# Two-layer modulated transformer trunk with mixed attention and routed experts

A Trainium2 kernel in Tile, and a series of changes to it. Each change is traced through the code, then its result is given.

The kernel runs two layers over a 256 by 1024 residual `X` held in SBUF: a mixer (`even_mixer` or `odd_mixer`), `out_proj`, then `moe`, followed by a final norm. Large weights stream by DMA into the 12 slots of `ring`, matmuls write four PSUM tags with two banks each, and the vector and scalar engines evacuate the banks and compute the softmax rows. The modulation vectors come from 12 chunks per layer: `fill` pops entries of `fills`, loads two slots of `ada_w` and calls `ada_step`, which serves `MOD[l, v]` or the shared gate tiles `GATE[2]` and `GATE[5]`. `fill` calls are spread through the mixers so that this work overlaps with attention. Dependencies tracked from tile accesses in code order place all semaphores, so each read sees the last write that precedes it in the code.

## The inputs

The reference program's inputs, by name, type and shape:

~~~text
x: float32 [1, 256, 1024]
c: float32 [1, 1024]
rel_table: float32 [32, 8]
router_w: float32 [1024, 16]
router_b: float32 [16]
final_norm: float32 [1024]
norm_mix: float32 [2, 1024]
norm_ffn: float32 [2, 1024]
ada_w: float32 [2, 1024, 6144]
ada_b: float32 [2, 6144]
moe_w_gate: float32 [2, 16, 1024, 512]
moe_w_up: float32 [2, 16, 1024, 512]
moe_w_down: float32 [2, 16, 512, 1024]
ev_w_in: float32 [1, 1024, 2840]
ev_w_out: float32 [1, 1024, 1024]
nsa_pos_k: float32 [1, 32, 64]
nsa_pos_v: float32 [1, 32, 64]
nsa_ck_w1: float32 [1, 2048, 256]
nsa_ck_w2: float32 [1, 256, 64]
nsa_cv_w1: float32 [1, 2048, 256]
nsa_cv_w2: float32 [1, 256, 64]
od_w_in: float32 [1, 1024, 1216]
od_w_out: float32 [1, 1024, 1024]
mla_q_norm: float32 [1, 256]
mla_kv_norm: float32 [1, 128]
mla_w_q_up: float32 [1, 256, 768]
mla_w_kv_up: float32 [1, 128, 1024]
swa_sinks: float32 [1, 8]
~~~

## The kernel

This version passes the check below. Parts that the changes do not touch are left out, as marked.

~~~python
import math
from contextlib import ExitStack
import numpy as np
import concourse.bass as bass
import concourse.tile as tile
from concourse import mybir
from concourse._compat import with_exitstack
F32 = mybir.dt.float32
I32 = mybir.dt.int32
AF = mybir.ActivationFunctionType
ALU = mybir.AluOpType
AX = mybir.AxisListType
ET = mybir.EngineType
PSUM = bass.MemoryType.PSUM
DRAM = bass.MemoryType.DRAM
S, D, P = 256, 1024, 128
NE, DE = 16, 512
CAP = 64
NEG = -1e30
EPS = 1e-6
RING = 12
def shape_constants():
    f = np.float32
    def bucket(d):
        d = np.maximum(d, 0)
        lp = 16 + (np.log(np.maximum(d, 1).astype(f) / f(16)) / f(math.log(64.0)) * f(16)).astype(np.int32)
        return np.where(d < 16, d, np.minimum(lp, 31))
    def indicator(dist):
        out = np.zeros((33, dist.size), f)
        out[bucket(dist), np.arange(dist.size)] = 1.0
        out[:, dist < 0] = 0.0
        out[32, dist < 0] = 1.0
        return out
    rev = indicator(255 - np.arange(384))
    fwd = indicator(np.arange(512) - 271)
    onehot = np.concatenate([rev, fwd], axis=1)
    i = np.arange(P)
    ident = np.eye(P, dtype=f)
    flip = np.ascontiguousarray(ident[::-1])
    swap = ident[(i + 64) % P]
    rot = np.zeros((P, P), f)
    for o in range(P):
        blk, r = o // 64 * 64, o % 64
        if r < 32:
            rot[blk + r + 32, o] = -1.0
        else:
            rot[blk + r - 32, o] = 1.0
    tri = (i[:, None] < i[None, :]).astype(f)
    caus = np.where(i[:, None] >= i[None, :], 0.0, NEG).astype(f)
    ind8 = (i[:, None] // 16 == np.arange(8)[None, :]).astype(f)
    cnt = np.zeros((S, 2, 32), f)
    for v, win in enumerate((512, 128)):
        b = bucket(np.arange(win))
        for t in range(S):
            cnt[t, v] = np.bincount(b[t + 1:win], minlength=32) if t + 1 < win else 0
    cnt = cnt.reshape(2, P, 64).transpose(1, 0, 2).reshape(P, 128)
    inv = (f(10000.0) ** (-np.arange(0, 64, 2, dtype=f) / f(64))).astype(f)
    ang = (np.arange(S, dtype=f)[:, None] * inv[None, :]).astype(f)
    cos = np.tile(np.cos(ang).T, (4, 1)).astype(f)
    sin = np.tile(np.sin(ang).T, (4, 1)).astype(f)
    iota = np.tile(np.arange(256, dtype=f)[None], (P, 1))
    rank = np.tile(np.concatenate([16 - np.arange(16), 4 - np.arange(4)]).astype(f)[None], (P, 1))
    late = np.ones((P, 2), f)
    late[:31, 0] = 0.0
    sets = [[("ident", ident), ("tri", tri), ("iota", iota), ("rank", rank)],
            [("flip", flip), ("swap", swap), ("ind8", ind8), ("late", late), ("cnt", cnt)],
            [("rot", rot), ("caus", caus), ("cos", cos), ("sin", sin), ("cnt1", cnt)]]
    where, at = {}, 0
    for i, parts in enumerate(sets):
        base = at
        for name, a in parts:
            where[name] = (i, at - base, a.shape[1])
            at += a.shape[1]
        where[i] = (base, at)
    return np.concatenate([a for parts in sets for _, a in parts], axis=1).astype(f), onehot, where
_CONST, _ONEHOT, _WHERE = shape_constants()
@with_exitstack
def trunk(ctx, tc, ins, out):
    nc = tc.nc
    mm, vec, act, pool, sp = nc.tensor.matmul, nc.vector, nc.scalar, nc.gpsimd, nc.sync
    cp = ctx.enter_context(tc.tile_pool(name="cp", bufs=1))
    ring = ctx.enter_context(tc.tile_pool(name="ring", bufs=RING))
    big = ctx.enter_context(tc.tile_pool(name="big", bufs=1))
    hp = ctx.enter_context(tc.tile_pool(name="hp", bufs=2))
    wk = ctx.enter_context(tc.tile_pool(name="wk", bufs=2))
    w4 = ctx.enter_context(tc.tile_pool(name="w4", bufs=4))
    ps = ctx.enter_context(tc.tile_pool(name="ps", bufs=2, space=PSUM))
    dr = ctx.enter_context(tc.tile_pool(name="dr", bufs=1, space=DRAM))
    def scope(name, bufs):
        return tc.tile_pool(name=name, bufs=bufs)
    def bank(tag, shape, name=None):
        t = ps.tile([P, 512], F32, tag=tag, name=name or tag)
        n = 1
        for s in shape[1:]:
            n *= s
        v = t[:shape[0], :n]
        if len(shape) == 3:
            v = v.rearrange("p (a b) -> p a b", b=shape[2])
        elif len(shape) == 4:
            v = v.rearrange("p (a b c) -> p a b c", b=shape[2], c=shape[3])
        return v
    def slot(n_k, n):
        t = ring.tile([P, 2048], F32, tag="w", name="slot")
        return t[:, :n_k * n].rearrange("p (k f) -> p k f", k=n_k)
    class Rows:
        def __init__(self, tiles):
            self.rows = [t[:, k, :] for t, n in tiles for k in range(n)]
        def __getitem__(self, k):
            return self.rows[k]
    def load_k8(src):
        v = src.rearrange("(p k) f -> p k f", k=8)
        tiles = []
        for h in range(2):
            t = slot(4, src.shape[1])
            sp.dma_start(t, v[:, 4 * h:4 * h + 4, :])
            tiles.append((t, 4))
        return Rows(tiles)
    def load_chunks(parts, n, per):
        tiles = []
        for c0 in range(0, n, per):
            t = slot(per, 2048 // per)
            parts(t, c0)
            tiles.append((t, per))
        return Rows(tiles)
    def load_rows(src, per=2):
        v = src.rearrange("(i r) n -> r i n", r=P)
        return load_chunks(lambda t, c: sp.dma_start(t, v[:, c:c + per, :]), src.shape[0] // P, per)
    def load_pair_rows(src):
        def parts(t, c):
            for a in range(2):
                v = src[256 * a:256 * a + 256].rearrange("(p d) n -> d p n", d=64)
                sp.dma_start(t[64 * a:64 * a + 64], v[:, c:c + 2, :])
        return load_chunks(parts, 4, 2)
    flip_flop = [0]
    def evac(o, i, scale=None):
        flip_flop[0] ^= 1
        if flip_flop[0]:
            if scale is None:
                act.copy(o, i)
            else:
                act.activation(o, i, AF.Copy, scale=scale)
        elif scale is None:
            vec.tensor_copy(o, i)
        else:
            vec.tensor_scalar(o, i, scale, None, ALU.mult)
    X = big.tile([P, 2, D], F32, name="X")
    cT = cp.tile([P, 8], F32, name="cT")
    act.dma_start(cT, ins["c"].rearrange("b (p k) -> p (b k)", k=8))
    KT = {}
    def load_const(i, pool_):
        a, b = _WHERE[i]
        KT[i] = pool_.tile([P, b - a], F32, name=f"K{i}")
        act.dma_start(KT[i], ins["k_const"][:, a:b])
    def const(name):
        i, a, n = _WHERE[name]
        return KT[i][:, a:a + n]
    load_const(0, cp)
    act.dma_start(X, ins["x"].rearrange("b (t p) d -> p (b t) d", p=P))
    ident = const("ident")
    TAB = cp.tile([33, 8], F32, name="TAB")
    vec.memset(TAB, NEG)
    act.dma_start(TAB[:32], ins["rel_table"])
    TABB = cp.tile([P, 32, 8], F32, name="TABB")
    act.dma_start(TABB.rearrange("p b h -> p (b h)"),
                  ins["rel_table"].rearrange("b h -> (b h)").unsqueeze(0).to_broadcast([P, 256]))
    RB = cp.tile([P, 16], F32, name="RB")
    act.dma_start(RB, ins["router_b"].unsqueeze(0).to_broadcast([P, 16]))
    SINK = cp.tile([P, 8], F32, name="SINK")
    act.dma_start(SINK, ins["swa_sinks"].to_broadcast([P, 8]))
    ADB = cp.tile([24, 512], F32, name="ADB")
    act.dma_start(ADB, ins["ada_b"].rearrange("l (n f) -> (l n) f", f=512))
    RW = cp.tile([P, 8, 16], F32, name="RW")
    act.dma_start(RW, ins["router_w"].rearrange("(p k) e -> p k e", k=8))
    NRM = cp.tile([P, 4, 8], F32, name="NRM")
    act.dma_start(NRM[:, 0:2], ins["norm_mix"].rearrange("l (p k) -> p l k", k=8))
    act.dma_start(NRM[:, 2:4], ins["norm_ffn"].rearrange("l (p k) -> p l k", k=8))
    ONES = cp.tile([P, P], F32, name="ONES")
    vec.memset(ONES, 1.0)
    csil = cp.tile([P, 8, 32], F32, name="csil")
    vec.memset(csil, 0.0)
    act.activation(csil[:, :, 0], cT, AF.Silu)
    def ada_chunk(layer, n, W):
        b = bank("mm", [P, 512])
        for k in range(8):
            g = (k % 4) * 32
            mm(b[g:g + 32], csil[:, k, :], W[k], start=k < 4, stop=k >= 5)
            if k == 4:
                r = layer * 12 + n
                mm(b[0:1], ident[0:24, r:r + 1], ADB, start=False, stop=True)
        t = wk.tile([P, 512], F32, tag="adac", name="adac")
        act.copy(t, b)
        return t
    MOD = {(l, v): cp.tile([P, 8], F32, name=f"mod{l}{v}") for l in range(2) for v in (0, 1, 3, 4)}
    GATE = {v: big.tile([P, D], F32, name=f"GATE{v}") for v in (2, 5)}
    def ada_load(layer, n):
        return load_k8(ins["ada_w"][layer][:, n * 512:(n + 1) * 512])
    def ada_step(layer, n, W):
        v, half = divmod(n, 2)
        t = ada_chunk(layer, n, W)
        if v in GATE:
            b = bank("tp", [P, 512])
# ... lines 202 to 209 left out
        if v in (0, 3):
            vec.tensor_copy(MOD[layer, v][sl], b)
        else:
            vec.scalar_tensor_tensor(MOD[layer, v][sl], b, 1.0, NRM[sl, (v // 3) * 2 + layer, :], ALU.add, ALU.mult)
    fills = []
    def fill(n=1):
        for _ in range(n):
            if fills:
                layer, c = fills.pop(0)
                ada_step(layer, c, ada_load(layer, c))
    BM = cp.tile([P, 8, 256], F32, name="BM")
    def bias_setup(BC):
        OH = slot(1, 896)[:33, 0, :]
        act.dma_start(OH, ins["k_onehot"])
        b = bank("sc", [8, 384])
        mm(b, TAB, OH[:, :384], start=True, stop=True)
        hk = slot(8, 256)
        line = hk[0:8, 0:2, :].rearrange("p a b -> p (a b)")[:, 0:384]
        vec.tensor_copy(line, b)
        scr = dr.tile([8, 384], F32, name="scr")
        act.dma_start(scr, line)
        act.dma_start(hk, bass.AP(scr.tensor, 0, [[1, P], [384, 8], [1, 256]]))
        for i in range(4):
            bb = bank("sc", [P, 2, 256])
            mm(bb, const("flip"), hk[:, 2 * i:2 * i + 2, :], start=True, stop=True)
            evac(BM[:, 2 * i:2 * i + 2, :], bb)
        vec.memset(BC, NEG)
        for t in range(2):
            bb = bank("sc", [P, 16, 8])
            for n in range(15):
                at = 384 + 271 - 31 - 16 * n + 128 * t
                mm(bb[:, n, :], OH[:, at:at + P], TAB, start=True, stop=True)
            vec.tensor_copy(BC[:, t, :, :, 0:15].rearrange("p g k n -> p k g n"),
                            bb[:, 0:15, :].rearrange("p n (k g) -> p k g n", k=2))
    def pad_table(pool_, cnt, t, name):
        cnt = cnt[:, t, :]
        neg = w4.tile([P, 32], F32, name="pneg", tag="pneg")
        vec.tensor_scalar(neg, cnt, 0.0, NEG, ALU.is_equal, ALU.mult)
        tn = pool_.tile([P, 8, 32], F32, name=name)
        vec.tensor_tensor(tn, TABB.rearrange("p b h -> p h b"), neg.unsqueeze(1).to_broadcast([P, 8, 32]), ALU.add)
        pm = pool_.tile([P, 8], F32, name=name + "m")
        vec.tensor_reduce(pm, tn, AX.X, ALU.max)
        return tn, pm, cnt
    def rstd(src, n, junk):
        ss = w4.tile([P, 1], F32, tag="ss", name="ss")
        act.activation(junk, src, AF.Square, accum_out=ss)
        r = w4.tile([P, 1], F32, tag="rs", name="rs")
        vec.tensor_scalar(r, ss, 1.0 / n, EPS, ALU.mult, ALU.add)
        act.activation(r, r, AF.Sqrt)
        vec.reciprocal(r, r)
        return r
    def norm_transpose(layer, v):
        sh, fa = MOD[layer, v], MOD[layer, v + 1]
        HT = hp.tile([P, 8, S], F32, name="HT", tag="HT")
        XN = big.tile([P, 2, D], F32, name="XN", tag="XN")
        for t in range(2):
            r = rstd(X[:, t, :], D, XN[:, t, :])
            vec.tensor_scalar(XN[:, t, :], X[:, t, :], r, None, ALU.mult)
        xk = XN.rearrange("p t (m k) -> p t k m", k=8)
        for k2 in range(4):
            b = bank("tp", [P, 2, 256])
            for kk in range(2):
                for t in range(2):
                    nc.tensor.transpose(b[:, kk, t * P:(t + 1) * P], xk[:, t, 2 * k2 + kk, :], ident)
            for kk in range(2):
                k = 2 * k2 + kk
                if kk == 0:
                    vec.tensor_scalar(HT[:, k, :], b[:, kk, :], fa[:, k:k + 1], sh[:, k:k + 1], ALU.mult, ALU.add)
                else:
                    act.activation(HT[:, k, :], b[:, kk, :], AF.Identity, bias=sh[:, k:k + 1], scale=fa[:, k:k + 1])
        return XN, HT
    def proj_t(HT, W, cols, tag="mm"):
        b = bank(tag, [P, S])
        for k in range(8):
            if isinstance(cols, int):
                mm(b, W[k][:, cols:cols + P], HT[:, k, :], start=k == 0, stop=k == 7)
            else:
                for i, c0 in enumerate(cols):
                    mm(b[64 * i:64 * i + 64], W[k][:, c0:c0 + 64], HT[:, k, :], start=k == 0, stop=k == 7)
        return b
    def proj_r(HT, W, c0, n, t, tag="mm"):
        b = bank(tag, [P, n])
        for k in range(8):
            mm(b, HT[:, k, t * P:(t + 1) * P], W[k][:, c0:c0 + n], start=k == 0, stop=k == 7)
        return b
    def block_diag(big, name, n):
        t = big.tile([P, n, 2, S], F32, name="bd" + name, tag=name)
        pool.memset(t[0:64, :, 1, :], 0.0)
        pool.memset(t[64:128, :, 0, :], 0.0)
        return t
    def to_block_diag(dst, b):
        vec.tensor_copy(dst[0:64, 0, :], b[0:64])
        act.copy(dst[64:128, 1, :], b[64:128])
    def softmax_rows(scores, heads, t, bias, mx, S_t):
        n = P * (t + 1)
        for a, h in enumerate(heads):
            bs = bias(h)
            vec.tensor_tensor_reduce(out=S_t[:, a, :n], in0=scores[:, a, :n], in1=bs[:, 256 - n:256], scale=1.0,
                                     scalar=-3.0e38, op0=ALU.add, op1=ALU.max, accum_out=mx[:, h:h + 1])
    def attend(wk, pairs, score, bias, values, o_pairs, pads=None, weight=None, o_start=True, o_stop=True):
        for i, heads in enumerate(pairs):
            PT = wk.tile([P, 2, 384], F32, tag="PT", name="PT")
            for t in range(2):
                n = P * (t + 1)
                sc = bank("sc", [P, 2, n])
                score(i, t, sc)
                S_t = wk.tile([P, 2, S], F32, tag="St", name="St")
                mx = w4.tile([P, 8], F32, tag="mx", name="mx")
                softmax_rows(sc, heads, t, bias, mx, S_t)
                h0, st = heads[0], heads[1] - heads[0]
                hs = slice(h0, heads[1] + 1, st)
                nm = w4.tile([P, 8], F32, tag="nm", name="nm")
                if pads is not None:
                    pads[t]["max"](mx, hs)
                vec.tensor_scalar(nm[:, hs], mx[:, hs], -1.0, None, ALU.mult)
                l = w4.tile([P, 8], F32, tag="l", name="l")
                for a, h in enumerate(heads):
                    act.activation(S_t[:, a, :n], S_t[:, a, :n], AF.Exp, bias=nm[:, h:h + 1], accum_out=l[:, h:h + 1])
                if pads is not None:
                    pads[t]["sum"](l, nm, hs, heads)
                r = w4.tile([P, 8], F32, tag="r", name="r")
                vec.reciprocal(r[:, hs], l[:, hs])
                if weight is not None:
                    vec.tensor_tensor(r[:, hs], r[:, hs], weight(t)[:, hs], ALU.mult)
                for a, h in enumerate(heads):
                    vec.tensor_scalar(S_t[:, a, :n], S_t[:, a, :n], r[:, h:h + 1], None, ALU.mult)
                tp = bank("tp", [P, 2, n])
                for a in range(2):
                    for kb in range(t + 1):
                        nc.tensor.transpose(tp[:, a, kb * P:(kb + 1) * P], S_t[:, a, kb * P:(kb + 1) * P], ident)
                if t == 0:
                    evac(PT[:, :, 0:P], tp)
                else:
                    evac(PT[:, :, P:3 * P], tp)
            for a in range(2):
                mm(o_pairs(i, a)[:, 0:256], values(i, a, 0), PT[:, a, 0:256], start=o_start, stop=False,
                   skip_group_check=True)
            for a in range(2):
                mm(o_pairs(i, a)[:, 128:256], values(i, a, 1), PT[:, a, 256:384], start=False, stop=o_stop,
                   skip_group_check=True)
    def out_proj(OT, wA, wB):
        gate = GATE[2]
        for t in range(2):
            for half in range(2):
                b = bank("mm", [P, 512])
                for k in range(8):
                    W = wA if k < 4 else wB
                    mm(b, OT[:, k, t * P:(t + 1) * P], W[k % 4][:, half * 512:half * 512 + 512], start=k == 0, stop=k == 7)
                sl = slice(half * 512, half * 512 + 512)
                tmp = wk.tile([P, 512], F32, tag="tmp", name="tmp")
                vec.tensor_tensor(tmp, b, gate[:, sl], ALU.mult)
                vec.tensor_tensor(X[:, t, sl], X[:, t, sl], tmp, ALU.add)
    @with_exitstack
    def even_mixer(ctx, big, BC, OT, HT):
        cp = big
        w_in = ins["ev_w_in"][0]
        Wc = load_k8(w_in[:, 512:1024])
        W1 = [load_rows(ins[nm][0], 8) for nm in ("nsa_ck_w1", "nsa_cv_w1")]
        W2 = cp.tile([P, 2, 2, 64], F32, name="W2")
        POS = cp.tile([P, 2, 16], F32, name="POS")
        pr = cp.tile([16, 2, P], F32, name="pr")
        for i, (a, b) in enumerate((("nsa_ck_w2", "nsa_pos_k"), ("nsa_cv_w2", "nsa_pos_v"))):
            act.dma_start(W2[:, i], ins[a][0].rearrange("(f p) d -> p f d", p=P))
            act.dma_start(pr[:, i], ins[b][0].rearrange("(m l) d -> m (l d)", l=2))
        for i in range(2):
            b = bank("tp", [P, 16])
            nc.tensor.transpose(b, pr[:, i, :], ident[:16, :16])
            vec.tensor_copy(POS[:, i], b)
        VC = cp.tile([P, 4, 2, 64], F32, name="VC")
        KC = cp.tile([P, 32], F32, name="KC")
        with scope("evw", 2) as wk:
            b1 = bank("o", [P, 256], name="cmp1")
            for i in range(2):
                b = proj_t(HT, Wc, 128 * i)
                t1 = wk.tile([P, 272], F32, tag="kct", name="kct")
# ... lines 385 to 388 left out
                xb = wk.tile([P, 2, 288], F32, tag="xb", name="xb", bufs=1)
# ... lines 390 to 394 left out
                xp = wk.tile([P, 16, 2, 16], F32, tag="xp", name="xp")
# ... lines 396 to 402 left out
            h1 = wk.tile([96, 256], F32, tag="h1", name="h1", bufs=1)
            pool.memset(h1, 0.0)
            for i in range(2):
                sl = slice(64 * i, 64 * i + 32)
                src = b1[sl]
                g1 = wk.tile([96, 256], F32, tag="g1", name="g1", bufs=1)
# ... lines 409 to 414 left out
            h1t = wk.tile([P, 2, 5, 32], F32, tag="h1t", name="h1t", bufs=1)
# ... lines 416 to 422 left out
            for kv in range(2):
                for f in range(2):
                    mm(b[64 * kv:64 * kv + 64, 16 * kv:16 * kv + 16], W2[:, 0, f, :], h1t[:, f, 0, 16 * kv:16 * kv + 16],
                       start=f == 0, stop=f == 1)
            for kv in range(2):
                vec.tensor_copy(KC[64 * kv:64 * kv + 64, 16 * kv:16 * kv + 16], b[64 * kv:64 * kv + 64, 16 * kv:16 * kv + 16])
            b = bank("tp", [P, 64])
            for f in range(2):
                mm(b, h1t[:, f, 1:5, :].rearrange("p r n -> p (r n)"), W2[:, 1, f, :], start=f == 0, stop=f == 1)
            vec.tensor_tensor(VC.rearrange("p a b d -> p (a b) d"), b.unsqueeze(1).to_broadcast([P, 8, 64]),
                              const("ind8").unsqueeze(2).to_broadcast([P, 8, 64]), ALU.mult)
        fill(1)
        Wq = load_k8(w_in[:, 0:512])
        Ww = load_k8(w_in[:, 1024:1304])
        KS = block_diag(big, "KS", 2)
        VS = big.tile([P, 2, 2, P], F32, name="VS")
        to_block_diag(KS[:, 0], proj_t(HT, Wc, 256))
        for t in range(2):
            evac(VS[:, 0, t, :], proj_r(HT, Wc, 384, P, t))
        QA = big.tile([P, 4, S], F32, name="QA")
        for p_ in range(4):
            evac(QA[:, p_, :], proj_t(HT, Wq, [64 * p_, 256 + 64 * p_]), scale=0.125)
        fill(1)
        to_block_diag(KS[:, 1], proj_t(HT, Ww, 0))
        GT = cp.tile([P, 2, 24], F32, name="GT")
        for t in range(2):
            b = proj_r(HT, Ww, 128, 152, t)
            evac(VS[:, 1, t, :], b[:, 0:P])
            act.activation(GT[:, t, :], b[:, P:152], AF.Tanh, scale=0.5)
        vec.tensor_scalar(GT, GT, 0.5, 0.5, ALU.mult, ALU.add)
        gates = GT.rearrange("p t (h b) -> p t b h", b=3)
        at = ctx.enter_context(scope("at", 2))
        PC = big.tile([P, 2, P], F32, name="PC")
        for t in range(2):
            b = bank("sc", [P, 8, 16])
            for p_ in range(4):
                mm(b[:, 2 * p_:2 * p_ + 2, :].rearrange("p a n -> p (a n)"), QA[:, p_, t * P:(t + 1) * P], KC,
                   start=True, stop=True)
            s = at.tile([P, 8, 16], F32, tag="scc", name="scc")
            vec.tensor_tensor(s, b, BC[:, t].rearrange("p g k n -> p (g k) n"), ALU.add)
            mx = w4.tile([P, 8], F32, tag="mx", name="mx")
            vec.tensor_reduce(mx, s, AX.X, ALU.max)
            vec.tensor_tensor(s, s, mx.unsqueeze(2).to_broadcast([P, 8, 16]), ALU.subtract)
            act.activation(s, s, AF.Exp)
            l = w4.tile([P, 8], F32, tag="l", name="l")
            vec.tensor_reduce(l, s, AX.X, ALU.add)
            r = w4.tile([P, 8], F32, tag="r", name="r")
# ... lines 470 to 479 left out
        def pad_ops(t):
            tn, pm, cnt = pad[t]
            def fmax(mx, hs):
                vec.tensor_tensor(mx[:, hs], mx[:, hs], pm[:, hs], ALU.max)
            def fsum(l, nm, hs, heads):
                e = w4.tile([P, 2, 32], F32, tag="pade", name="pade")
                ps_ = w4.tile([P, 2], F32, tag="pads", name="pads")
                for a, h in enumerate(heads):
                    act.activation(e[:, a, :], tn[:, h, :], AF.Exp, bias=nm[:, h:h + 1])
                vec.tensor_tensor(e, e, cnt.unsqueeze(1).to_broadcast([P, 2, 32]), ALU.mult)
                vec.tensor_reduce(ps_, e, AX.X, ALU.add)
                vec.tensor_tensor(l[:, hs], l[:, hs], ps_, ALU.add)
            return {"max": fmax, "sum": fsum}
        bias = lambda h: BM[:, h, :]
        o_bank = {}
        def head_pairs(i, a):
            return o_bank[i][64 * a:64 * a + 64]
        for i in range(4):
            o_bank[i] = bank("o", [P, 256])
            mm(o_bank[i], VC[:, i].rearrange("p a d -> p (a d)"), PC.rearrange("p t q -> p (t q)"), start=True, stop=False,
               skip_group_check=True)
            pr = [(i, i + 4)]
            for br in range(2):
                def score(_, t, sc, br=br, i=i):
                    mm(sc, QA[:, i, t * P:(t + 1) * P], KS[:, br, :, 0:P * (t + 1)], start=True, stop=True)
                attend(at, pr, score, bias, lambda _, a, kb, br=br: VS[:, br, kb, 64 * a:64 * a + 64],
                       lambda _, a, i=i: o_bank[i][64 * a:64 * a + 64],
                       pads=[pad_ops(0), pad_ops(1)] if br else None,
                       weight=lambda t, br=br: gates[:, t, 1 + br, :], o_start=False, o_stop=br == 1)
            evac(OT[:, i, :], o_bank[i])
            fill(1)
        Wqb = load_k8(w_in[:, 1304:1816])
        Wkb = load_k8(w_in[:, 1816:2328])
        Wvb = load_k8(w_in[:, 2328:2840])
        KB = block_diag(hp, "HT", 4)
        QB = big.tile([P, 4, S], F32, name="QB")
        VB = big.tile([P, 2, 512], F32, name="VB")
        for i in range(4):
            evac(QB[:, i, :], proj_t(HT, Wqb, 128 * i), scale=0.125)
        for i in range(4):
            to_block_diag(KB[:, i], proj_t(HT, Wkb, 128 * i))
        fill(2)
        for t in range(2):
            evac(VB[:, t, :], proj_r(HT, Wvb, 0, 512, t))
        for i in range(4):
            ob = bank("o", [P, 256])
            def score(_, t, sc, i=i):
                mm(sc, QB[:, i, t * P:(t + 1) * P], KB[:, i, :, 0:P * (t + 1)], start=True, stop=True)
            attend(at, [(2 * i, 2 * i + 1)], score, bias,
                   lambda _, a, kb, i=i: VB[:, kb, 128 * i + 64 * a:128 * i + 64 * a + 64],
                   lambda _, a, ob=ob: ob[64 * a:64 * a + 64])
            evac(OT[:, 4 + i, :], ob)
            fill(1)
    def moe(cp, wk, layer):
        sh, fa, gate = MOD[layer, 3], MOD[layer, 4], GATE[5]
        XN, HT = norm_transpose(layer, 3)
        lg = bank("sc", [P, 2, 16])
        for t in range(2):
            for k in range(8):
                mm(lg[:, t, :], HT[:, k, t * P:(t + 1) * P], RW[:, k, :], start=k == 0, stop=k == 7)
        A_ = cp.tile([P, 2, 16], F32, tag="aff", name="aff")
        act.activation(A_, lg, AF.Sigmoid)
        Bi = cp.tile([P, 2, 4, 4], F32, tag="biased", name="biased")
        B16 = Bi.rearrange("p t g e -> p t (g e)")
        vec.tensor_tensor(B16, A_, RB.unsqueeze(1).to_broadcast([P, 2, 16]), ALU.add)
        B8 = Bi.rearrange("p t g e -> p (t g) e")
        pr = cp.tile([P, 8, 6], F32, tag="prs", name="prs")
# ... lines 547 to 549 left out
        gs = cp.tile([P, 2, 4], F32, tag="gs", name="gs")
# ... lines 551 to 554 left out
        def first_max(src, rk, n, nm):
            m = cp.tile([P, 2], F32, tag=nm + "m", name="fm")
            vec.tensor_reduce(m, src, AX.X, ALU.max)
            key = cp.tile([P, 2, n], F32, tag=nm + "k", name="fk")
# ... lines 559 to 561 left out
            o = cp.tile([P, 2, n], F32, tag=nm + "o", name="fo")
# ... lines 563 to 567 left out
        M1 = first_max(B16, r16, 16, "f1")
        vec.scalar_tensor_tensor(B16, M1, 3.0 * NEG, B16, ALU.mult, ALU.add)
        M2 = first_max(B16, r16, 16, "f2")
        M = cp.tile([P, 2, 16], F32, tag="M", name="M")
        vec.tensor_tensor(M, M1, M2, ALU.add)
        Wt = cp.tile([P, 2, 16], F32, tag="Wt", name="Wt")
        vec.tensor_tensor(Wt, A_, M, ALU.mult)
        ws = cp.tile([P, 2], F32, tag="ws", name="ws")
        vec.tensor_reduce(ws, Wt, AX.X, ALU.add)
        vec.reciprocal(ws, ws)
        vec.tensor_tensor(Wt, Wt, ws.unsqueeze(2).to_broadcast([P, 2, 16]), ALU.mult)
        pb = bank("sc", [P, 2, 16])
        mm(pb[:, 0, :], const("tri"), M[:, 0, :], start=True, stop=True)
        mm(pb[:, 1, :], ONES, M[:, 0, :], start=True, stop=False)
        mm(pb[:, 1, :], const("tri"), M[:, 1, :], start=False, stop=True)
        pos = cp.tile([P, 2, 16], F32, tag="pos", name="pos")
        vec.scalar_tensor_tensor(pos, pb, 1000.0, M, ALU.add, ALU.mult)
        vec.tensor_scalar(pos, pos, 1000.0, None, ALU.subtract)
        cb = bank("sc", [P, 16])
        for t in range(2):
            mm(cb, ONES, M[:, t, :], start=t == 0, stop=t == 1)
        cm = cp.tile([1, 3, 8], F32, tag="cm", name="cm")
        vec.tensor_reduce(cm[:, 0, :], cb[0:1].rearrange("p (q a) -> p q a", a=2), AX.X, ALU.max)
        vec.tensor_scalar(cm[:, 1, :], cm[:, 0, :], float(CAP), None, ALU.is_gt)
        for r in (2, 3):
            vec.tensor_scalar(cm[:, 2, :], cm[:, 0, :], float(r * CAP), None, ALU.is_gt)
            vec.tensor_tensor(cm[:, 1, :], cm[:, 1, :], cm[:, 2, :], ALU.add)
        more = cp.tile([1, 8], I32, tag="more", name="more")
# ... lines 596 to 600 left out
        def pick(e0, n, r, weighted, o=None):
            iota = const("iota")[:, r * CAP:(r + 1) * CAP].unsqueeze(1).to_broadcast([P, n, CAP])
            if o is None:
                o = wk.tile([P, 2, n, CAP], F32, tag="pick", name="pick")
            es = slice(e0, e0 + n)
            for t in range(2):
                vec.tensor_tensor(o[:, t], iota, pos[:, t, es].unsqueeze(2).to_broadcast([P, n, CAP]), ALU.is_equal)
                if weighted:
                    vec.tensor_tensor(o[:, t], o[:, t], Wt[:, t, es].unsqueeze(2).to_broadcast([P, n, CAP]), ALU.mult)
            return o
        def gather(XG, o, n):
            for k in range(8):
                b = bank("tp", [P, n * CAP])
                for t in range(2):
                    mm(b, xk[:, t, k, :], o[:, t].rearrange("p e s -> p (e s)"), start=t == 0, stop=t == 1)
                if k % 2:
                    act.activation(XG[:, k, :], b, AF.Identity, bias=sh[:, k:k + 1], scale=fa[:, k:k + 1])
                else:
                    vec.tensor_scalar(XG[:, k, :], b, fa[:, k:k + 1], sh[:, k:k + 1], ALU.mult, ALU.add)
# ... lines 620 to 634 left out
        def slots_t(SW, pp, SWT):
            st = bank("tp", [P, 2, P])
            for t in range(2):
                nc.tensor.transpose(st[:, t, :], SW[:, t, 2 * pp:2 * pp + 2, :].rearrange("p e s -> p (e s)"), ident)
            act.copy(SWT, st)
        def down(hT, SWT, Wd, extra=None):
            for half in range(2):
# ... lines 642 to 644 left out
                    for a in range(2):
                        mm(y[64 * a:64 * a + 64], hT[:, k, 64 * a:64 * a + 64], Wd[a][half][:, k, :], start=k == 0, stop=k == 3)
                if extra is None:
                    yg = wk.tile([P, 512], F32, tag="yg", name="yg")
                else:
                    yg = extra
                vec.tensor_tensor(yg, y, gate[:, sl], ALU.mult)
                for t in range(2):
                    cb = bank("tp", [P, 512])
                    mm(cb, SWT[:, t, :], yg, start=True, stop=True)
                    vec.tensor_tensor(X[:, t, sl], X[:, t, sl], cb, ALU.add)
        def load_down(src):
            v = src.rearrange("(p k) f -> p k f", k=4)
            tiles = []
            for h in range(2):
                t = slot(4, 512)
                sp.dma_start(t, v[:, :, 512 * h:512 * h + 512])
                tiles.append(t)
            return tiles
        HX = cp.tile([P, 3, 4, P], F32, name="HX")
        pick_x = cp.tile([P, 2, 2, CAP], F32, name="pick_x")
        XG_x = cp.tile([P, 8, 2 * CAP], F32, name="XG_x")
        row_x = cp.tile([P, 512], F32, name="row_x")
        SWT_x = cp.tile([P, 2, P], F32, name="SWT_x")
        def more_gate_up(n, r, e0, W):
            if r <= 3:
                with tc.If(n >= r):
                    pick(e0, 2, r, False, pick_x)
                    gather(XG_x, pick_x, 2)
                    gate_up(XG_x, 0, *W, HX[:, r - 1], row_x)
                    more_gate_up(n, r + 1, e0, W)
        def more_down(n, r, e0, Wd):
            if r <= 3:
                with tc.If(n >= r):
                    pick(e0, 2, r, True, pick_x)
                    slots_t(pick_x, 0, SWT_x)
                    down(HX[:, r - 1], SWT_x, Wd, row_x)
                    more_down(n, r + 1, e0, Wd)
        for q in range(4):
            o = pick(4 * q, 4, 0, False)
            XG = hp.tile([P, 8, 4 * CAP], F32, tag="HT", name="XG")
            gather(XG, o, 4)
            SW = pick(4 * q, 4, 0, True)
            for pp in range(2):
                e0 = 4 * q + 2 * pp
                W = [[load_k8(ins[nm][layer][e0 + a]) for a in range(2)] for nm in ("moe_w_gate", "moe_w_up")]
                hT = wk.tile([P, 4, P], F32, tag="hT", name="hT")
                gate_up(XG, pp, *W, hT, wk.tile([P, 512], F32, tag="hid", name="hid"))
                SWT = wk.tile([P, 2, P], F32, tag="SWT", name="SWT")
                slots_t(SW, pp, SWT)
                more_gate_up(rounds[e0 // 2], 1, e0, W)
                Wd = [load_down(ins["moe_w_down"][layer][e0 + a]) for a in range(2)]
                down(hT, SWT, Wd)
                more_down(rounds[e0 // 2], 1, e0, Wd)
    def odd_mixer(big, wk, OT, HT):
        cp = big
        load_const(2, big)
        w_in = ins["od_w_in"][0]
        W0 = load_k8(w_in[:, 0:448])
        W1 = load_k8(w_in[:, 448:960])
        W2 = load_k8(w_in[:, 960:1216])
        Wqu = slot(2, 768)
        sp.dma_start(Wqu, ins["mla_w_q_up"][0].rearrange("(k p) f -> p k f", p=P))
        Wku = slot(1, 1024)
        sp.dma_start(Wku, ins["mla_w_kv_up"][0].rearrange("(k p) f -> p k f", p=P))
        QN = cp.tile([P, 3], F32, name="QN")
        qr = cp.tile([3, P], F32, name="qr")
        act.dma_start(qr[0:2], ins["mla_q_norm"].rearrange("o (k p) -> (o k) p", p=P))
        act.dma_start(qr[2:3], ins["mla_kv_norm"])
        b = bank("tp", [P, 3])
        nc.tensor.transpose(b, qr, ident[:3, :3])
        vec.tensor_copy(QN, b)
        CT = big.tile([P, 3, S], F32, name="CT")
        for t in range(2):
            b = proj_r(HT, W0, 0, 384, t)
            cl = wk.tile([P, 384], F32, tag="cl", name="cl")
            r = rstd(b[:, 0:256], 256, cl[:, 0:256])
            vec.tensor_scalar(cl[:, 0:256], b[:, 0:256], r, None, ALU.mult)
            r = rstd(b[:, 256:384], 128, cl[:, 256:384])
            vec.tensor_scalar(cl[:, 256:384], b[:, 256:384], r, None, ALU.mult)
            tb = bank("tp", [P, 3, P])
            for k in range(3):
                nc.tensor.transpose(tb[:, k, :], cl[:, k * P:(k + 1) * P], ident)
            for k in range(3):
                vec.tensor_scalar(CT[:, k, t * P:(t + 1) * P], tb[:, k, :], QN[:, k:k + 1], None, ALU.mult)
        def rope(b, dst, scale):
            raw = wk.tile([P, S], F32, tag="raw", name="raw")
# ... lines 732 to 737 left out
            tmp = wk.tile([P, S], F32, tag="ropet", name="ropet")
# ... lines 739 to 741 left out
        KR = block_diag(big, "KR", 1)
        def put_k(raw, tmp):
            vec.tensor_tensor(KR[0:64, 0, 0, :], raw[0:64], tmp[0:64], ALU.add)
            vec.tensor_tensor(KR[64:128, 0, 1, :], raw[64:128], tmp[64:128], ALU.add)
        rope(proj_t(HT, W0, [384, 384]), put_k, 1.0)
        qs = 192.0 ** -0.5
        qkn = hp.tile([P, 2, 4, S], F32, name="qkn", tag="HT")
        QN_, KN = qkn[:, 0], qkn[:, 1]
        QR = big.tile([P, 2, S], F32, name="QRo")
# ... lines 751 to 764 left out
            def put_q(raw, tmp, i=i):
                vec.tensor_tensor(QR[:, i, :], raw, tmp, ALU.add)
            rope(b, put_q, qs)
        VM = big.tile([P, 2, 4, P], F32, name="VM")
# ... lines 769 to 773 left out
        CM = big.tile([P, 256], F32, name="CM")
        pool.memset(CM[:, 0:P], 0.0)
        pool.tensor_copy(CM[:, P:256], const("caus"))
        for i in range(2):
            ob = [bank("o", [P, 256]) for _ in range(2)]
            def score(_, t, sc, i=i):
                n = P * (t + 1)
                for a in range(2):
                    mm(sc[:, a, :], QN_[:, 2 * i + a, t * P:(t + 1) * P], KN[:, 2 * i + a, 0:n], start=a == 0, stop=False,
                       skip_group_check=True)
                mm(sc, QR[:, i, t * P:(t + 1) * P], KR[:, 0, :, 0:n], start=False, stop=True, skip_group_check=True)
            attend(wk, [(2 * i, 2 * i + 1)], score, lambda h: CM, lambda _, a, kb, i=i: VM[:, kb, 2 * i + a, :],
                   lambda _, a, ob=ob: ob[a])
            for a in range(2):
                evac(OT[:, 2 * i + a, :], ob[a])
            fill(2)
        for h in range(8):
            pool.affine_select(BM[:, h, 0:P], BM[:, h, 0:P], [[1, P]], ALU.is_ge, NEG, base=-1, channel_multiplier=-1)
        KS = block_diag(big, "KS", 2)
        to_block_diag(KS[:, 0], proj_t(HT, W2, 0))
        VS = big.tile([P, 2, 2, P], F32, name="VS", tag="VS")
        for t in range(2):
            evac(VS[:, 0, t, :], proj_r(HT, W2, P, P, t))
        QA = big.tile([P, 4, S], F32, name="QA", tag="QA")
        for p_ in range(4):
            evac(QA[:, p_, :], proj_t(HT, W1, [64 * p_, 256 + 64 * p_]), scale=0.125)
        tn, pm, cnt = pad_table(cp, const("cnt1").rearrange("p (t v b) -> p t v b", t=2, v=2)[:, :, 1, :], 0, "pads0")
        pmx = cp.tile([P, 8], F32, name="pmx")
        vec.tensor_tensor(pmx, pm, SINK, ALU.max)
        def pad_ops(t):
            def fmax(mx, hs):
                vec.tensor_tensor(mx[:, hs], mx[:, hs], (SINK if t else pmx)[:, hs], ALU.max)
            def fsum(l, nm, hs, heads):
                e = w4.tile([P, 2], F32, tag="sne", name="sne")
                vec.tensor_tensor(e, SINK[:, hs], nm[:, hs], ALU.add)
                act.activation(e, e, AF.Exp)
                vec.tensor_tensor(l[:, hs], l[:, hs], e, ALU.add)
                if t == 0:
                    e = w4.tile([P, 2, 32], F32, tag="pade", name="pade")
                    ps_ = w4.tile([P, 2], F32, tag="pads", name="pads")
                    for a, h in enumerate(heads):
                        act.activation(e[:, a, :], tn[:, h, :], AF.Exp, bias=nm[:, h:h + 1])
                    vec.tensor_tensor(e, e, cnt.unsqueeze(1).to_broadcast([P, 2, 32]), ALU.mult)
                    vec.tensor_reduce(ps_, e, AX.X, ALU.add)
                    vec.tensor_tensor(l[:, hs], l[:, hs], ps_, ALU.add)
            return {"max": fmax, "sum": fsum}
        for i in range(4):
            ob = bank("o", [P, 256])
            def score(_, t, sc, i=i):
                mm(sc, QA[:, i, t * P:(t + 1) * P], KS[:, 0, :, 0:P * (t + 1)], start=True, stop=True)
            attend(wk, [(i, i + 4)], score, lambda h: BM[:, h, :], lambda _, a, kb: VS[:, 0, kb, 64 * a:64 * a + 64],
                   lambda _, a, ob=ob: ob[64 * a:64 * a + 64], pads=[pad_ops(0), pad_ops(1)])
            evac(OT[:, 4 + i, :], ob)
            fill(1)
    def new_ot():
        return big.tile([P, 8, S], F32, name="OT", tag="XN")
    fills += [(0, n) for n in range(12)] + [(1, n) for n in range(4)]
    fill(4)
    with scope("ev", 1) as e1:
        load_const(1, e1)
        BC = e1.tile([P, 2, 4, 2, 16], F32, name="BC")
        bias_setup(BC)
        _, HT = norm_transpose(0, 0)
        OT = new_ot()
        even_mixer(e1, BC, OT, HT)
    wo = ins["ev_w_out"][0]
    wA, wB = load_pair_rows(wo[0:512]), load_rows(wo[512:1024])
    out_proj(OT, wA, wB)
    fill(16)
    with scope("m0", 1) as e1, scope("m0w", 2) as e2:
        moe(e1, e2, 0)
    fills += [(1, n) for n in range(4, 12)]
    with scope("od", 1) as e1, scope("odw", 2) as e2:
        _, HT = norm_transpose(1, 0)
        OT = new_ot()
        odd_mixer(e1, e2, OT, HT)
    wo = ins["od_w_out"][0]
    wA, wB = load_rows(wo[0:512]), load_pair_rows(wo[512:1024])
    out_proj(OT, wA, wB)
    fill(8)
    with scope("m1", 1) as e1, scope("m1w", 2) as e2:
        moe(e1, e2, 1)
    FN = big.tile([P, D], F32, name="FN", tag="GATE2")
    act.dma_start(FN, ins["final_norm"].unsqueeze(0).to_broadcast([P, D]))
    XO = big.tile([P, 2, D], F32, name="XO", tag="XN")
    for t in range(2):
        r = rstd(X[:, t, :], D, XO[:, t, :])
        vec.scalar_tensor_tensor(XO[:, t, :], X[:, t, :], r, FN, ALU.mult, ALU.mult)
        sp.dma_start(out[0, t * P:(t + 1) * P, :], XO[:, t, :])
_INS = ["x", "c", "rel_table", "router_w", "router_b", "final_norm", "norm_mix", "norm_ffn", "ada_w", "ada_b",
        "moe_w_gate", "moe_w_up", "moe_w_down", "ev_w_in", "ev_w_out", "nsa_pos_k", "nsa_pos_v", "nsa_ck_w1",
        "nsa_ck_w2", "nsa_cv_w1", "nsa_cv_w2", "od_w_in", "od_w_out", "mla_q_norm", "mla_kv_norm", "mla_w_q_up",
        "mla_w_kv_up", "swa_sinks"]
def kernel(**inputs):
# ... lines 868 to 873 left out
    for name, a in data.items():
        arrays[f"in_{name}_dram"] = a
        args[name] = nc.dram_tensor(f"in_{name}_dram", a.shape, mybir.dt.from_np(a.dtype), kind="ExternalInput").ap()
    out = nc.dram_tensor("out_0_dram", (1, S, D), F32, kind="ExternalOutput").ap()
    with tile.TileContext(nc) as tc:
        trunk(tc, args, out)
    r = _run(nc, [arrays], core_ids=[0])
    return r.results[0]["out_0_dram"]
~~~

## The check

Each version is built for the chip and then run in the instruction-level simulator with its race detector on. The run must end, and the outputs must be finite and agree with the reference within bounds. A version can fail by a data race (a PSUM bank conflict among them), a semaphore race, a deadlock, NaN or inf, wrong values, a read of memory that it has not written, or a refusal by the build. The simulator fills memory that was never written with NaN and refuses most reads of bytes that still belong to an earlier tile. Tile gives a tile its slot at its first write; tiles of one tag take their slots in the order in which the code first writes them, while other ready work may be reordered; a deadlock over slots is found when the kernel is built.

## Change 1, to the kernel above

~~~diff
--- before.py
+++ after.py
@@ -74,8 +74,12 @@
         where[i] = (base, at)
     return np.concatenate([a for parts in sets for _, a in parts], axis=1).astype(f), onehot, where
 _CONST, _ONEHOT, _WHERE = shape_constants()
+def MARK(name):
+    pass
+def DUMP(d):
+    pass
 @with_exitstack
-def trunk(ctx, tc, ins, out):
+def trunk(ctx, tc, ins, out, taps=None):
     nc = tc.nc
     mm, vec, act, pool, sp = nc.tensor.matmul, nc.vector, nc.scalar, nc.gpsimd, nc.sync
     cp = ctx.enter_context(tc.tile_pool(name="cp", bufs=1))
@@ -88,6 +92,9 @@
     dr = ctx.enter_context(tc.tile_pool(name="dr", bufs=1, space=DRAM))
     def scope(name, bufs):
         return tc.tile_pool(name=name, bufs=bufs)
+    def tap(name, t):
+        if taps is not None and name in taps:
+            sp.dma_start(taps[name], t)
     def bank(tag, shape, name=None):
         t = ps.tile([P, 512], F32, tag=tag, name=name or tag)
         n = 1
@@ -431,7 +438,7 @@
                 mm(b, h1t[:, f, 1:5, :].rearrange("p r n -> p (r n)"), W2[:, 1, f, :], start=f == 0, stop=f == 1)
             vec.tensor_tensor(VC.rearrange("p a b d -> p (a b) d"), b.unsqueeze(1).to_broadcast([P, 8, 64]),
                               const("ind8").unsqueeze(2).to_broadcast([P, 8, 64]), ALU.mult)
-        fill(1)
+            MARK("ev_qkv")
         Wq = load_k8(w_in[:, 0:512])
         Ww = load_k8(w_in[:, 1024:1304])
         KS = block_diag(big, "KS", 2)
@@ -442,7 +449,6 @@
         QA = big.tile([P, 4, S], F32, name="QA")
         for p_ in range(4):
             evac(QA[:, p_, :], proj_t(HT, Wq, [64 * p_, 256 + 64 * p_]), scale=0.125)
-        fill(1)
         to_block_diag(KS[:, 1], proj_t(HT, Ww, 0))
         GT = cp.tile([P, 2, 24], F32, name="GT")
         for t in range(2):
@@ -451,6 +457,7 @@
             act.activation(GT[:, t, :], b[:, P:152], AF.Tanh, scale=0.5)
         vec.tensor_scalar(GT, GT, 0.5, 0.5, ALU.mult, ALU.add)
         gates = GT.rearrange("p t (h b) -> p t b h", b=3)
+        MARK("ev_cmp")
         at = ctx.enter_context(scope("at", 2))
         PC = big.tile([P, 2, P], F32, name="PC")
         for t in range(2):
@@ -490,6 +497,7 @@
                 vec.tensor_reduce(ps_, e, AX.X, ALU.add)
                 vec.tensor_tensor(l[:, hs], l[:, hs], ps_, ALU.add)
             return {"max": fmax, "sum": fsum}
+        MARK("ev_nsa")
         bias = lambda h: BM[:, h, :]
         o_bank = {}
         def head_pairs(i, a):
@@ -507,7 +515,7 @@
                        pads=[pad_ops(0), pad_ops(1)] if br else None,
                        weight=lambda t, br=br: gates[:, t, 1 + br, :], o_start=False, o_stop=br == 1)
             evac(OT[:, i, :], o_bank[i])
-            fill(1)
+        MARK("ev_moba")
         Wqb = load_k8(w_in[:, 1304:1816])
         Wkb = load_k8(w_in[:, 1816:2328])
         Wvb = load_k8(w_in[:, 2328:2840])
@@ -518,7 +526,6 @@
             evac(QB[:, i, :], proj_t(HT, Wqb, 128 * i), scale=0.125)
         for i in range(4):
             to_block_diag(KB[:, i], proj_t(HT, Wkb, 128 * i))
-        fill(2)
         for t in range(2):
             evac(VB[:, t, :], proj_r(HT, Wvb, 0, 512, t))
         for i in range(4):
@@ -529,7 +536,6 @@
                    lambda _, a, kb, i=i: VB[:, kb, 128 * i + 64 * a:128 * i + 64 * a + 64],
                    lambda _, a, ob=ob: ob[64 * a:64 * a + 64])
             evac(OT[:, 4 + i, :], ob)
-            fill(1)
     def moe(cp, wk, layer):
         sh, fa, gate = MOD[layer, 3], MOD[layer, 4], GATE[5]
         XN, HT = norm_transpose(layer, 3)
@@ -576,6 +582,7 @@
         vec.tensor_reduce(ws, Wt, AX.X, ALU.add)
         vec.reciprocal(ws, ws)
         vec.tensor_tensor(Wt, Wt, ws.unsqueeze(2).to_broadcast([P, 2, 16]), ALU.mult)
+        tap(f"wt{layer}", Wt)
         pb = bank("sc", [P, 2, 16])
         mm(pb[:, 0, :], const("tri"), M[:, 0, :], start=True, stop=True)
         mm(pb[:, 1, :], ONES, M[:, 0, :], start=True, stop=False)
@@ -653,6 +660,7 @@
                     cb = bank("tp", [P, 512])
                     mm(cb, SWT[:, t, :], yg, start=True, stop=True)
                     vec.tensor_tensor(X[:, t, sl], X[:, t, sl], cb, ALU.add)
+        MARK(f"exp{layer}")
         def load_down(src):
             v = src.rearrange("(p k) f -> p k f", k=4)
             tiles = []
@@ -786,7 +794,7 @@
                    lambda _, a, ob=ob: ob[a])
             for a in range(2):
                 evac(OT[:, 2 * i + a, :], ob[a])
-            fill(2)
+        MARK("swa")
         for h in range(8):
             pool.affine_select(BM[:, h, 0:P], BM[:, h, 0:P], [[1, P]], ALU.is_ge, NEG, base=-1, channel_multiplier=-1)
         KS = block_diag(big, "KS", 2)
@@ -824,35 +832,55 @@
             attend(wk, [(i, i + 4)], score, lambda h: BM[:, h, :], lambda _, a, kb: VS[:, 0, kb, 64 * a:64 * a + 64],
                    lambda _, a, ob=ob: ob[64 * a:64 * a + 64], pads=[pad_ops(0), pad_ops(1)])
             evac(OT[:, 4 + i, :], ob)
-            fill(1)
     def new_ot():
         return big.tile([P, 8, S], F32, name="OT", tag="XN")
+    MARK("ada0")
     fills += [(0, n) for n in range(12)] + [(1, n) for n in range(4)]
     fill(4)
     with scope("ev", 1) as e1:
         load_const(1, e1)
         BC = e1.tile([P, 2, 4, 2, 16], F32, name="BC")
+        MARK("bias")
         bias_setup(BC)
+        MARK("norm0")
         _, HT = norm_transpose(0, 0)
+        tap("hT0", HT)
+        MARK("even")
         OT = new_ot()
         even_mixer(e1, BC, OT, HT)
+        DUMP(dict(cp=cp, ring=ring, big=big, wk=wk, w4=w4, ev=e1))
+        tap("ot0", OT)
+    MARK("evout")
     wo = ins["ev_w_out"][0]
     wA, wB = load_pair_rows(wo[0:512]), load_rows(wo[512:1024])
     out_proj(OT, wA, wB)
+    tap("x0", X)
     fill(16)
+    MARK("moe0")
     with scope("m0", 1) as e1, scope("m0w", 2) as e2:
         moe(e1, e2, 0)
+        DUMP(dict(cp=cp, ring=ring, big=big, wk=wk, w4=w4, m=e1, mw=e2))
+    tap("x1", X)
+    MARK("norm1")
     fills += [(1, n) for n in range(4, 12)]
     with scope("od", 1) as e1, scope("odw", 2) as e2:
         _, HT = norm_transpose(1, 0)
+        MARK("odd")
         OT = new_ot()
         odd_mixer(e1, e2, OT, HT)
+        DUMP(dict(cp=cp, ring=ring, big=big, wk=wk, w4=w4, ev=e1, evw=e2))
+        tap("ot1", OT)
+    MARK("odout")
     wo = ins["od_w_out"][0]
     wA, wB = load_rows(wo[0:512]), load_pair_rows(wo[512:1024])
     out_proj(OT, wA, wB)
+    tap("x2", X)
     fill(8)
+    MARK("moe1")
     with scope("m1", 1) as e1, scope("m1w", 2) as e2:
         moe(e1, e2, 1)
+    tap("x3", X)
+    MARK("final")
     FN = big.tile([P, D], F32, name="FN", tag="GATE2")
     act.dma_start(FN, ins["final_norm"].unsqueeze(0).to_broadcast([P, D]))
     XO = big.tile([P, 2, D], F32, name="XO", tag="XN")
~~~

The change adds no-op `MARK`/`DUMP` hooks and an optional `tap`, and removes every `fill` call inside `even_mixer` and `odd_mixer`, leaving `fill(4)`, `fill(16)` and `fill(8)` in the main sequence. Two things are to be checked: whether the `ring` slots of `Wc`, `Wq` and `Ww` are still obtained without deadlock, and whether `GATE[2]` holds the current layer's values when each `out_proj` reads it.

`load_k8` claims two of the `RING = 12` slots per call. When `Ww` is loaded, the only earlier `ring` tiles with readers still to come in the code are `Wc`, for `proj_t(HT, Wc, 256)` and `proj_r(HT, Wc, 384, P, t)`, and `Wq`. That makes two plus two plus two slots, six of 12. The removed `fill` calls take claims away here, and the later `fill(16)` and `fill(8)` read each chunk right after loading it, so no claim waits on a later one and there is no deadlock.

`GATE[2]` comes from `big.tile` with no memset, and is filled only through `ada_step`, where `v, half = divmod(n, 2)` gives `v` = 2 for chunks 4 and 5. `fills` starts with 16 entries and `fill(4)` pops (0, 0) to (0, 3). `even_mixer` now pops none, so (0, 4) and (0, 5) wait for `fill(16)`, which stands after `out_proj(OT, wA, wB)`.

The first `out_proj` thus runs `vec.tensor_tensor(tmp, b, gate[:, sl], ALU.mult)` on bytes never written. Layer 1's chunks 4 and 5 likewise wait for `fill(8)`, after the second `out_proj`, but the first read comes earlier and fails.

Verdict: it reads memory that it has not written, or goes out of bounds.

Result: the version read memory that it had not written, or went out of bounds.

~~~text
RuntimeError: Attempt to read data for sbuf tensor GATE2_113 (id: 26) accessed memory that's uninitialized
~~~

## Change 2, to the kernel above

~~~diff
--- before.py
+++ after.py
@@ -74,8 +74,12 @@
         where[i] = (base, at)
     return np.concatenate([a for parts in sets for _, a in parts], axis=1).astype(f), onehot, where
 _CONST, _ONEHOT, _WHERE = shape_constants()
+def MARK(name):
+    pass
+def DUMP(d):
+    pass
 @with_exitstack
-def trunk(ctx, tc, ins, out):
+def trunk(ctx, tc, ins, out, taps=None):
     nc = tc.nc
     mm, vec, act, pool, sp = nc.tensor.matmul, nc.vector, nc.scalar, nc.gpsimd, nc.sync
     cp = ctx.enter_context(tc.tile_pool(name="cp", bufs=1))
@@ -88,6 +92,9 @@
     dr = ctx.enter_context(tc.tile_pool(name="dr", bufs=1, space=DRAM))
     def scope(name, bufs):
         return tc.tile_pool(name=name, bufs=bufs)
+    def tap(name, t):
+        if taps is not None and name in taps:
+            sp.dma_start(taps[name], t)
     def bank(tag, shape, name=None):
         t = ps.tile([P, 512], F32, tag=tag, name=name or tag)
         n = 1
@@ -431,7 +438,7 @@
                 mm(b, h1t[:, f, 1:5, :].rearrange("p r n -> p (r n)"), W2[:, 1, f, :], start=f == 0, stop=f == 1)
             vec.tensor_tensor(VC.rearrange("p a b d -> p (a b) d"), b.unsqueeze(1).to_broadcast([P, 8, 64]),
                               const("ind8").unsqueeze(2).to_broadcast([P, 8, 64]), ALU.mult)
-        fill(1)
+            MARK("ev_qkv")
         Wq = load_k8(w_in[:, 0:512])
         Ww = load_k8(w_in[:, 1024:1304])
         KS = block_diag(big, "KS", 2)
@@ -442,7 +449,6 @@
         QA = big.tile([P, 4, S], F32, name="QA")
         for p_ in range(4):
             evac(QA[:, p_, :], proj_t(HT, Wq, [64 * p_, 256 + 64 * p_]), scale=0.125)
-        fill(1)
         to_block_diag(KS[:, 1], proj_t(HT, Ww, 0))
         GT = cp.tile([P, 2, 24], F32, name="GT")
         for t in range(2):
@@ -451,6 +457,7 @@
             act.activation(GT[:, t, :], b[:, P:152], AF.Tanh, scale=0.5)
         vec.tensor_scalar(GT, GT, 0.5, 0.5, ALU.mult, ALU.add)
         gates = GT.rearrange("p t (h b) -> p t b h", b=3)
+        MARK("ev_cmp")
         at = ctx.enter_context(scope("at", 2))
         PC = big.tile([P, 2, P], F32, name="PC")
         for t in range(2):
@@ -490,6 +497,7 @@
                 vec.tensor_reduce(ps_, e, AX.X, ALU.add)
                 vec.tensor_tensor(l[:, hs], l[:, hs], ps_, ALU.add)
             return {"max": fmax, "sum": fsum}
+        MARK("ev_nsa")
         bias = lambda h: BM[:, h, :]
         o_bank = {}
         def head_pairs(i, a):
@@ -508,6 +516,7 @@
                        weight=lambda t, br=br: gates[:, t, 1 + br, :], o_start=False, o_stop=br == 1)
             evac(OT[:, i, :], o_bank[i])
             fill(1)
+        MARK("ev_moba")
         Wqb = load_k8(w_in[:, 1304:1816])
         Wkb = load_k8(w_in[:, 1816:2328])
         Wvb = load_k8(w_in[:, 2328:2840])
@@ -518,7 +527,6 @@
             evac(QB[:, i, :], proj_t(HT, Wqb, 128 * i), scale=0.125)
         for i in range(4):
             to_block_diag(KB[:, i], proj_t(HT, Wkb, 128 * i))
-        fill(2)
         for t in range(2):
             evac(VB[:, t, :], proj_r(HT, Wvb, 0, 512, t))
         for i in range(4):
@@ -529,7 +537,6 @@
                    lambda _, a, kb, i=i: VB[:, kb, 128 * i + 64 * a:128 * i + 64 * a + 64],
                    lambda _, a, ob=ob: ob[64 * a:64 * a + 64])
             evac(OT[:, 4 + i, :], ob)
-            fill(1)
     def moe(cp, wk, layer):
         sh, fa, gate = MOD[layer, 3], MOD[layer, 4], GATE[5]
         XN, HT = norm_transpose(layer, 3)
@@ -576,6 +583,7 @@
         vec.tensor_reduce(ws, Wt, AX.X, ALU.add)
         vec.reciprocal(ws, ws)
         vec.tensor_tensor(Wt, Wt, ws.unsqueeze(2).to_broadcast([P, 2, 16]), ALU.mult)
+        tap(f"wt{layer}", Wt)
         pb = bank("sc", [P, 2, 16])
         mm(pb[:, 0, :], const("tri"), M[:, 0, :], start=True, stop=True)
         mm(pb[:, 1, :], ONES, M[:, 0, :], start=True, stop=False)
@@ -653,6 +661,7 @@
                     cb = bank("tp", [P, 512])
                     mm(cb, SWT[:, t, :], yg, start=True, stop=True)
                     vec.tensor_tensor(X[:, t, sl], X[:, t, sl], cb, ALU.add)
+        MARK(f"exp{layer}")
         def load_down(src):
             v = src.rearrange("(p k) f -> p k f", k=4)
             tiles = []
@@ -786,7 +795,7 @@
                    lambda _, a, ob=ob: ob[a])
             for a in range(2):
                 evac(OT[:, 2 * i + a, :], ob[a])
-            fill(2)
+        MARK("swa")
         for h in range(8):
             pool.affine_select(BM[:, h, 0:P], BM[:, h, 0:P], [[1, P]], ALU.is_ge, NEG, base=-1, channel_multiplier=-1)
         KS = block_diag(big, "KS", 2)
@@ -824,35 +833,55 @@
             attend(wk, [(i, i + 4)], score, lambda h: BM[:, h, :], lambda _, a, kb: VS[:, 0, kb, 64 * a:64 * a + 64],
                    lambda _, a, ob=ob: ob[64 * a:64 * a + 64], pads=[pad_ops(0), pad_ops(1)])
             evac(OT[:, 4 + i, :], ob)
-            fill(1)
     def new_ot():
         return big.tile([P, 8, S], F32, name="OT", tag="XN")
+    MARK("ada0")
     fills += [(0, n) for n in range(12)] + [(1, n) for n in range(4)]
     fill(4)
     with scope("ev", 1) as e1:
         load_const(1, e1)
         BC = e1.tile([P, 2, 4, 2, 16], F32, name="BC")
+        MARK("bias")
         bias_setup(BC)
+        MARK("norm0")
         _, HT = norm_transpose(0, 0)
+        tap("hT0", HT)
+        MARK("even")
         OT = new_ot()
         even_mixer(e1, BC, OT, HT)
+        DUMP(dict(cp=cp, ring=ring, big=big, wk=wk, w4=w4, ev=e1))
+        tap("ot0", OT)
+    MARK("evout")
     wo = ins["ev_w_out"][0]
     wA, wB = load_pair_rows(wo[0:512]), load_rows(wo[512:1024])
     out_proj(OT, wA, wB)
+    tap("x0", X)
     fill(16)
+    MARK("moe0")
     with scope("m0", 1) as e1, scope("m0w", 2) as e2:
         moe(e1, e2, 0)
+        DUMP(dict(cp=cp, ring=ring, big=big, wk=wk, w4=w4, m=e1, mw=e2))
+    tap("x1", X)
+    MARK("norm1")
     fills += [(1, n) for n in range(4, 12)]
     with scope("od", 1) as e1, scope("odw", 2) as e2:
         _, HT = norm_transpose(1, 0)
+        MARK("odd")
         OT = new_ot()
         odd_mixer(e1, e2, OT, HT)
+        DUMP(dict(cp=cp, ring=ring, big=big, wk=wk, w4=w4, ev=e1, evw=e2))
+        tap("ot1", OT)
+    MARK("odout")
     wo = ins["od_w_out"][0]
     wA, wB = load_rows(wo[0:512]), load_pair_rows(wo[512:1024])
     out_proj(OT, wA, wB)
+    tap("x2", X)
     fill(8)
+    MARK("moe1")
     with scope("m1", 1) as e1, scope("m1w", 2) as e2:
         moe(e1, e2, 1)
+    tap("x3", X)
+    MARK("final")
     FN = big.tile([P, D], F32, name="FN", tag="GATE2")
     act.dma_start(FN, ins["final_norm"].unsqueeze(0).to_broadcast([P, D]))
     XO = big.tile([P, 2, D], F32, name="XO", tag="XN")
~~~

The change adds no-op `MARK`/`DUMP` hooks and an optional `tap`, keeps `fill(1)` in `even_mixer`'s first attention loop, and removes the other `fill` calls in both mixers. Two things are to be checked: whether `GATE[2]` holds layer 0's chunks 4 and 5 before the first `out_proj`, and whether it holds layer 1's before the second.

`fills` starts as (0, 0) to (0, 11) and (1, 0) to (1, 3). `fill(4)` pops (0, 0) to (0, 3). The four trips of the first attention loop each run `fill(1)` and pop (0, 4) to (0, 7). Since `v, half = divmod(n, 2)` maps chunks 4 and 5 to `v` = 2, both halves of layer 0's `GATE[2]` precede the first `out_proj` in the code. `fill(16)` then pops the remaining eight entries before the first `moe`, so `MOD[0, 4]`, `GATE[5]` and layer 1's first two `MOD` vectors are also in time.

`fills += [(1, n) for n in range(4, 12)]` then queues eight entries. `odd_mixer` has lost its `fill(2)` and `fill(1)` calls, so none is popped there. (1, 4) and (1, 5) are popped by `fill(8)`, which follows the second `out_proj`.

`GATE[2]` is one tile shared by both layers, so `gate = GATE[2]` still holds layer 0's values at that read, and the later write is ordered behind it. Layer 1's mixer output is scaled by the wrong gate before it is added into `X`: finite, wrong numbers.

Verdict: it gives wrong values.

Result: the version gave wrong values.

~~~text
output 0 (1, 256, 1024): relative error 9.885e-01 (under 2e-2 is asked for); farthest at (0, 79, 555): 20.743812561035156 for -15.527642250061035
~~~

## Change 3, to the kernel above

~~~diff
--- before.py
+++ after.py
@@ -74,8 +74,12 @@
         where[i] = (base, at)
     return np.concatenate([a for parts in sets for _, a in parts], axis=1).astype(f), onehot, where
 _CONST, _ONEHOT, _WHERE = shape_constants()
+def MARK(name):
+    pass
+def DUMP(d):
+    pass
 @with_exitstack
-def trunk(ctx, tc, ins, out):
+def trunk(ctx, tc, ins, out, taps=None):
     nc = tc.nc
     mm, vec, act, pool, sp = nc.tensor.matmul, nc.vector, nc.scalar, nc.gpsimd, nc.sync
     cp = ctx.enter_context(tc.tile_pool(name="cp", bufs=1))
@@ -88,6 +92,9 @@
     dr = ctx.enter_context(tc.tile_pool(name="dr", bufs=1, space=DRAM))
     def scope(name, bufs):
         return tc.tile_pool(name=name, bufs=bufs)
+    def tap(name, t):
+        if taps is not None and name in taps:
+            sp.dma_start(taps[name], t)
     def bank(tag, shape, name=None):
         t = ps.tile([P, 512], F32, tag=tag, name=name or tag)
         n = 1
@@ -431,7 +438,7 @@
                 mm(b, h1t[:, f, 1:5, :].rearrange("p r n -> p (r n)"), W2[:, 1, f, :], start=f == 0, stop=f == 1)
             vec.tensor_tensor(VC.rearrange("p a b d -> p (a b) d"), b.unsqueeze(1).to_broadcast([P, 8, 64]),
                               const("ind8").unsqueeze(2).to_broadcast([P, 8, 64]), ALU.mult)
-        fill(1)
+            MARK("ev_qkv")
         Wq = load_k8(w_in[:, 0:512])
         Ww = load_k8(w_in[:, 1024:1304])
         KS = block_diag(big, "KS", 2)
~~~

The change adds no-op `MARK` and `DUMP`, an unused `tap` helper and a `taps` parameter, and replaces the `fill(1)` before the `Wq` load with a `MARK` call inside the `evw` scope. Two things are to be checked: whether the remaining `fill` calls write each `MOD` and `GATE` tile before its first reader, and whether `ring` slots still free in order for `Wq` and `Ww`.

`fills` holds 16 entries and `fill(4)` pops (0, 0) to (0, 3), which serve `MOD[0, 0]` and `MOD[0, 1]` for `norm_transpose(0, 0)`. `even_mixer` now pops 1 + 4 + 2 + 4 = 11. The `fill(1)` after `QA` takes (0, 4), the first attention loop (0, 5) to (0, 8), `fill(2)` takes (0, 9) and (0, 10), and the second loop (0, 11) to (1, 2). Chunks 4 and 5 are `GATE[2]`, so it is complete before `out_proj`, and chunks 6 to 11, which the first `moe` reads, are popped in `even_mixer` too. The leftover (1, 3), half of `MOD[1, 1]`, is popped by `fill(16)`, well before `norm_transpose(1, 0)`. The eight entries of layer 1 go to `odd_mixer`'s 2 × 2 + 4 × 1 pops, before the second `out_proj`.

`Wc`, `Wq` and `Ww` each claim two `ring` slots. `even_mixer` names its `W1` on no printed line below the `evw` block, so its slots depend only on earlier code. At the `Ww` load only `Wc` and `Wq` have readers still to come, which makes six of 12 slots with `Ww`. Every claim can be met, and every tile is written before it is read.

Verdict: it passes the check.

Result: the version passed the check.
